# A change to a kernel

A Trainium2 kernel in raw Bass. Each change is traced through the code before it is run; then its result is given, and at the end why.

## The inputs

From the reference program:

~~~python
D_MODEL = 1024
BATCH = 1
SEQ = 1024
DEPTH = 1
CHUNK = 64
GDN_DK = 128
GDN_DV = 128
GDN_HEADS = D_MODEL // GDN_DV
GDN_QK_W = GDN_HEADS * GDN_DK
GDN_V_W = GDN_HEADS * GDN_DV
GDN_CONV = 4
GDN_CONV_W = 2 * GDN_QK_W + GDN_V_W
L2_EPS = 1e-6
RMS_EPS = 1e-6
SWA_HEAD_DIM = 64
SWA_Q_HEADS = D_MODEL // SWA_HEAD_DIM
SWA_KV_HEADS = 2
SWA_GROUP = SWA_Q_HEADS // SWA_KV_HEADS
SWA_Q_W = SWA_Q_HEADS * SWA_HEAD_DIM
SWA_KV_W = SWA_KV_HEADS * SWA_HEAD_DIM
WINDOW = 128
WIN_CHUNKS = WINDOW // CHUNK
N_BUCKETS = 32
MAX_DISTANCE = 128
PROJ_SIZES = (GDN_CONV_W, GDN_V_W, GDN_HEADS, GDN_HEADS, SWA_Q_W, SWA_KV_W, SWA_KV_W, D_MODEL, D_MODEL)
PROJ_WIDTH = sum(PROJ_SIZES)
N_GROUPS = 4
EXPERTS_PER_GROUP = 8
N_EXPERTS = N_GROUPS * EXPERTS_PER_GROUP
TOP_K = 2
EXPERT_FF = D_MODEL // 2
EXPERT_BLOCK = 256
LN_EPS = 1e-5
DEEPNORM_ALPHA = (2 * DEPTH) ** 0.25
DEEPNORM_BETA = (8 * DEPTH) ** -0.25
kernel_name = 'hybrid_gdn_swa_sink_hmoe_deepnorm_block'
~~~

The reference program's inputs, by name, type and shape:

~~~text
x: float32 [1, 1024, 1024]
c: float32 [1, 1024]
ln_in_g: float32 [1024]
ln_in_b: float32 [1024]
rel_bias: float32 [32, 16]
w_ada: float32 [1, 1024, 6144]
b_ada: float32 [1, 6144]
w_in: float32 [1, 1024, 7440]
conv_w: float32 [1, 4, 3072]
a_log: float32 [1, 8]
dt_bias: float32 [1, 8]
gdn_norm_w: float32 [1, 128]
sinks: float32 [1, 16]
w_out: float32 [1, 1024, 1024]
ln1_g: float32 [1, 1024]
ln1_b: float32 [1, 1024]
w_group: float32 [1, 1024, 4]
b_group: float32 [1, 4]
w_router: float32 [1, 1024, 32]
b_router: float32 [1, 32]
w_gate: float32 [1, 32, 1024, 512]
w_up: float32 [1, 32, 1024, 512]
w_down: float32 [1, 32, 512, 1024]
ln2_g: float32 [1, 1024]
ln2_b: float32 [1, 1024]
~~~

## The kernel

This version passes the check below. Parts that the changes do not touch are left out, as marked.

~~~python
from contextlib import ExitStack
import numpy as np
import concourse.bass as bass
from concourse import mybir
F32 = mybir.dt.float32
F16 = mybir.dt.float16
U32 = mybir.dt.uint32
I32 = mybir.dt.int32
ALU = mybir.AluOpType
ACT = mybir.ActivationFunctionType
X = mybir.AxisListType.X
P = 128
# ... lines 13 to 16 left out
CHUNK = 64
H = 8
# ... lines 19 to 22 left out
LEVELS = 6
# ... lines 24 to 38 left out
for _name, _w in (("ident", P), ("ones", P), ("cum", P), ("chunk_ones", P), ("half", 2 * P), ("ident_chunk", CHUNK), ("mask_t", CHUNK),
                  ("mask_s", CHUNK), ("level", LEVELS * CHUNK), ("before", P), ("iota", P), ("token", 2 * TC),
# ... lines 41 to 57 left out
def constants():
# ... lines 59 to 70 left out
    put("ident_chunk", (ic == jc) * 1.0)
    put("mask_t", np.where(jc >= ic, 0.0, -BIG))
    put("mask_s", np.where(ic > jc, 0.0, -BIG))
    put("level", np.concatenate([((ic >> (k + 1) == jc >> (k + 1)) & ((ic >> k) % 2 == 1) & ((jc >> k) % 2 == 0)) * 1.0
                                 for k in range(LEVELS)], 1))
# ... lines 76 to 101 left out
class Memory:
# ... lines 103 to 113 left out
    def const(self, name, rows=P):
        a, w = CONST[name]
        return self.table[0:rows, a:a + w]
# ... lines 117 to 156 left out
        last = pe.matmul(m.ps[:, 2 * j + half, :], m.gate16[n % 2][:, j, wp, k, :], m.u[:, up, k, half * 512:half * 512 + 512],
                         start=(t == 0), stop=(t == 3 * KC - 1))
    if end == 6 * KC:
        last.then_inc(m.gate_mm, 1)
def prepare(nc, m, a):
# ... lines 162 to 164 left out
    with ExitStack() as ctx:
# ... lines 166 to 192 left out
        ps = m.ps
# ... lines 194 to 216 left out
        def _(pe):
            pe.wait_ge(table_in, 16)
            pe.wait_ge(vecs_in, 32)
            pe.transpose(ps[:, 0, 0:VEC_N], vec_rows[:], m.const("ident")[0:VEC_N, 0:VEC_N])
            pe.transpose(ps[:, 0, VEC_N:VEC_N + 96], conv_rows[:], m.const("ident")[0:96, 0:96]).then_inc(vecs_t, 1)
# ... lines 222 to 228 left out
            def columns(n):
                pe.wait_ge(row_ok[n], 1)
                for j in range(4 * n, 4 * n + 4):
                    last = pe.transpose(ps[:, 6, j:j + 1], ada_row[0:1, j * P:(j + 1) * P], m.const("ident")[0:1, 0:1])
                last.then_inc(cols_mm, 1)
            def turn(n):
# ... lines 235 to 237 left out
                for c in range(4):
                    last = pe.transpose(ps[:, 2 + n % 4, c * P:(c + 1) * P], x[:, 4 * half + c, k * P:(k + 1) * P], m.const("ident"))
# ... lines 240 to 258 left out
            for j in range(KC):
                last = pe.matmul(ps[:, 6, KC + j:KC + j + 1], part[:, j * P:(j + 1) * P], m.const("ones")[:, 0:1], start=True, stop=True)
# ... lines 261 to 264 left out
            for n in range(4, 2 * KC):
                turn(n)
                keys(n - 4)
                if n == 8:
                    pe.wait_ge(rel_in, 16)
                    pe.wait_ge(rest_in, 16)
                    pe.matmul(ps[0:QH, 7, 0:320], rel[:], m.const("one_hot", BUCKETS), start=True, stop=True).then_inc(bias_mm, 1)
# ... lines 272 to 359 left out
def attention(nc, m, a):
# ... lines 361 to 366 left out
    with ExitStack() as ctx:
# ... lines 368 to 384 left out
        ps, sinks = m.ps, m.small[:, 16:32]
# ... lines 386 to 398 left out
        def _(pe):
# ... lines 400 to 440 left out
            def turn(t):
# ... lines 442 to 444 left out
                for h in range(4):
                    for s in range(2):
                        at = (h % 2) * 2 * P + s * P
                        last = pe.transpose(ps[:, 4 + h // 2, at:at + P], pr[:, t % 2, h, s * P:(s + 1) * P], m.const("ident"))
# ... lines 449 to 532 left out
        def _(dve):
# ... lines 534 to 582 left out
            step(nc.vector.tensor_tensor(bias[:], bias[:], m.const("window").rearrange("p (o j) -> p o j", o=1).to_broadcast([P, QH, KEYS]), ALU.add))
# ... lines 584 to 593 left out
def project(nc, m, a):
# ... lines 595 to 600 left out
    with ExitStack() as ctx:
# ... lines 602 to 610 left out
        rows = m.o[:, 6:8, :]
# ... lines 612 to 634 left out
        ps = m.ps
# ... lines 636 to 642 left out
        def _(sp):
# ... lines 644 to 663 left out
            sp.dma_start(rows[:, 0, :], a["ln_in_g"].rearrange("(o d) -> o d", o=1).to_broadcast([P, D])).then_inc(rows_in, 16)
            sp.dma_start(rows[:, 1, :], a["ln_in_b"].rearrange("(o d) -> o d", o=1).to_broadcast([P, D])).then_inc(rows_in, 16)
# ... lines 666 to 702 left out
        def _(pe):
# ... lines 704 to 714 left out
            def extras(p):
                if p in KEYED:
# ... lines 717 to 719 left out
                    for b in range(2):
                        for half in range(2):
                            last = pe.matmul(ps[0:1, 4 + 2 * b + half, :], m.const("ones")[:, 0:1], sq[:, b, half * 512:half * 512 + 512],
                                             start=True, stop=True)
                    last.then_inc(ssq_mm, 1)
                for n in ADA_AT.get(p, ()):
# ... lines 726 to 734 left out
                    pe.matmul(ps[0:1, ada_bank(n), :], m.const("ones")[:, 0:1], part[:, n % 2, :], start=True, stop=True).then_inc(ada_mm, 1)
                if p == 8:
                    pe.wait_ge(g_ok, 1)
                    for n, lhs in enumerate((m.const("cum"), m.const("chunk_ones"), m.const("half")[:, 0:P], m.const("half")[:, P:])):
                        last = pe.matmul(ps[:, 7, n * 64:(n + 1) * 64], lhs, tab[:, :, G, :], start=True, stop=True)
                    last.then_inc(sums_mm, 1)
                if p == 9:
                    pe.wait_ge(ada_ok, 6)
                    pe.wait_ge(tab_ok, 1)
                    pe.transpose(ps[0:TC * H, 5, 0:P], sc[:, 3].rearrange("p c h -> p (c h)"), m.const("ident")).then_inc(gc_t, 1)
                    pe.wait_ge(ssq_in, 16)
                    pe.transpose(ps[:, 6, 0:TC * H], ssq_rows[:], m.const("ident")[0:TC * H, 0:TC * H]).then_inc(ssq_t, 1)
# ... lines 747 to 816 left out
        def _(dve):
# ... lines 818 to 896 left out
            def residual(c):
                if c == 0:
                    dve.wait_ge(rows_in, 32)
                    step(nc.vector.tensor_scalar(rows[:], rows[:], ALPHA, None, ALU.mult))
                    step.settle()
                for h in range(2):
                    dve.wait_ge(z_in[h], 16 * (c + 1))
                    step(nc.vector.tensor_scalar(z[:, h, :], z[:, h, :], m.ln_mv[:, c, 0:1], m.ln_rstd[:, c:c + 1], ALU.subtract, ALU.mult))
                    step.settle()
                    step(nc.vector.tensor_tensor(z[:, h, :], z[:, h, :], rows[:, 0, h * 512:h * 512 + 512], ALU.mult))
                    step.settle()
                    nc.vector.tensor_tensor(z[:, h, :], z[:, h, :], rows[:, 1, h * 512:h * 512 + 512], ALU.add).then_inc(z_ok, 1)
            for p in range(PAIRS):
                if 1 <= p < PAIRS - 1:
                    split_low(p + 1)
                if p in PARTIAL_AT:
                    partial(PARTIAL_AT[p])
                if 2 <= p < 2 + TC:
                    residual(p - 2)
                if p < PAIRS - 1:
                    convolve(p)
                if p == 3:
                    partial(3)
                for n in ADA_AT.get(p - 1, ()):
                    row(n)
                if p == 10:
                    key_scalars()
                if p == 5:
                    nc.vector.memset(eps[:], NORM_EPS).then_inc(eps_ok, 1)
                    softplus_arguments()
                if p == 7:
                    log_decays()
                if p == 9:
                    decay_sums()
        @block.gpsimd
        def _(pool):
            for p in range(POOLED):
                if 2 <= p < 2 + TC:
                    for h in range(2):
                        pool.wait_ge(z_ok, 2 * (p - 2) + h + 1)
                        pool.dma_start(res_view[:, p - 2, h * 512:h * 512 + 512], z[:, h, :]).then_inc(z_out[h], 16)
                if p - 1 in KEYED:
                    for b in range(2):
                        n = (p - 1 - KEYED[0]) * 2 + b
                        pool.wait_ge(ssq_ok, n + 1)
                        pool.dma_start(m.ssq_dram[n:n + 1, :], ssq[:]).then_inc(ssq_out[b], 16)
                if p == 9:
                    for b in range(2):
                        pool.wait_ge(ssq_out[b], 64)
                    pool.dma_start(ssq_rows[:], m.ssq_dram.rearrange("h (c p) -> (h c) p", p=P)).then_inc(ssq_in, 16)
                for b in range(2):
                    n = p * 2 + b
                    pool.wait_ge(silu_ok, n + 1)
                    pool.dma_start(m.qkv_dram[n], silu[:, p % 2, b, :]).then_inc(stored[p % 2][b], 16)
                for n in ADA_AT.get(p - 1, ()):
                    pool.wait_ge(ada_ok, n + 1)
                    pool.dma_start(ada_flat[:, 2 * D + n * 512:2 * D + (n + 1) * 512], row_piece(n)).then_inc(ada_out[n % 2], 16)
            for b in range(2):
                pool.wait_ge(ssq_out[b], 16 * 4)
                pool.wait_ge(z_out[b], 16 * TC)
                pool.wait_ge(ada_out[b], 16 * 3)
def delta_rule(nc, m, a):
    with ExitStack() as ctx:
        tiles = m.tiles
        gb = m.gb
        eg = m.yb[:, 0:2, :].rearrange("p s (h t) -> p s h t", h=H)
        wide = lambda name: m.sb(name, [P, H, P], ctx=ctx)
        chunked = lambda name: m.sb(name, [P, H, CHUNK], ctx=ctx)
        xs, ds_, dt_, ln = chunked("decay_steps"), chunked("decay_s"), chunked("decay_t"), chunked("minus_lower")
        cm, at = m.sb("level_parts", [P, 2, H, CHUNK], ctx=ctx), m.sb("attention_t", [P, 2, H, CHUNK], ctx=ctx)
        t_, tt, nsb, ttb, ttw = chunked("inverse"), chunked("inverse_t"), chunked("level_product"), chunked("inverse_t_beta"), chunked("inverse_t_gc")
        vt, kt, kd, u, vn = wide("v_rows"), wide("k_rows"), wide("k_decayed"), wide("u_rows"), wide("v_new")
        s_, sg, orow = wide("state"), wide("state_decayed"), wide("output_rows")
        wq = m.sb("w_and_q", [P, 2, H, P], ctx=ctx)
        tab, egl = m.tab, m.egl
        G, GC, NBETA, EKD, BG, BETA = range(6)
        sems = {n: m.sem("delta_" + n) for n in (
            "x_ok ds_ok dt_ok scaled_ok kk_mm qk_mm "
            "ln_ok cm_ok t0_ok tt_mm tt0_ok n_mm n_ok x_mm tt_ok t_ok at_ok tok_mm v_ok k_ok kd_ok ttb_ok ttw_ok u_mm u_ok w_mm w_ok "
            "qg_ok sg_ok v_mm vn_ok dstate_mm s_ok o_mm o_row_ok o_t o_ok dve").split()}
        S = lambda name: sems[name]
        qkv_in = m.tile_in
        gb_in, eg_in = m.gb_in, [m.sem(f"delta_eg_in{side}") for side in range(2)]
        LAST_PAIR = 11
        raw, acc = m.raw, m.o[:, 0:2, :]
        last_silu = m.o[:, 4:6, :]
        conv = m.vecs[:, VEC_N:].rearrange("p (t n) -> p t n", t=4)
# ... lines 984 to 989 stand in the diff
        heads = lambda g: slice(4 * g, 4 * g + 4)
        at8 = lambda h: slice(h * CHUNK, (h + 1) * CHUNK)
        at4 = lambda h, half=0: slice(half * 256 + (h % 4) * CHUNK, half * 256 + (h % 4 + 1) * CHUNK)
        wide4 = lambda h: slice((h % 4) * P, (h % 4 + 1) * P)
        qkv = m.qkv_dram.rearrange("n p t -> p n t")
        gc_view = m.gc_dram.rearrange("(c h) x t -> c h x t", c=TC)
        col = lambda c, j, hs=slice(0, H): tab[:, c, j, hs].rearrange("p (h o) -> p h o", o=1)
        scalars = lambda c, j, n: col(c, j).to_broadcast([P, H, n])
        over = lambda name, k=0: m.const(name)[:, k * CHUNK:(k + 1) * CHUNK].rearrange("p (o t) -> p o t", o=1).to_broadcast([P, H, CHUNK])
        LAST = TC - 1
        block = ctx.enter_context(nc.Block())
        @block.sync
        def _(sp):
            def load_queries_keys(c):
                if c >= 2:
                    sp.wait_ge(S("tok_mm"), 2 * (c - 1))
                    sp.wait_ge(S("qg_ok"), c - 1)
                sp.dma_start(tiles[:, c % 2, 0:2 * H], qkv[:, 0:2 * H, c * P:(c + 1) * P]).then_inc(qkv_in[c % 2], 16)
            def load_values(c):
                sp.dma_start(tiles[:, c % 2, 2 * H:], qkv[:, 2 * H:, c * P:(c + 1) * P]).then_inc(v_in[c % 2], 16)
            def load_decays(c):
                if c >= 2:
                    sp.wait_ge(S("x_ok"), c - 1)
                    sp.wait_ge(S("qg_ok"), c - 1)
                if c >= 1:
                    for s in range(2):
                        sp.dma_start(gb[rows[s], c % 2], gc_view[c:c + 1, :, 0, rows[s]].to_broadcast([CHUNK, H, CHUNK])).then_inc(gb_in[c % 2], 16)
                sp.dma_start(eg[:, c % 2], gc_view[c:c + 1, :, 1, :].to_broadcast([P, H, P])).then_inc(eg_in[c % 2], 16)
            load_decays(0)
            load_decays(1)
            for b in range(2):
                sp.wait_ge(m.silu_ok, 2 * LAST_PAIR + b + 1)
                sp.dma_start(m.qkv_dram[2 * LAST_PAIR + b], last_silu[:, b, :]).then_inc(m.late_out, 16)
            sp.wait_ge(m.late_out, 16 * 6)
            load_values(0)
            load_values(1)
            for c in range(2, TC):
                load_decays(c)
                load_queries_keys(c)
                load_values(c)
                if c == 2:
                    load_gates(m, a, sp, 0)
        @block.tensor
        def _(pe):
            def similarities(c):
                side = c % 2
                pe.wait_ge(qkv_in[side], (c // 2 + 1) * 16)
                if c >= 1:
                    pe.wait_ge(S("tt_ok"), c * 10)
                    pe.wait_ge(S("t_ok"), c * 8)
                for b, first, signal in ((2, 8, "kk_mm"), (3, 0, "qk_mm")):
                    for h in range(H):
                        for r in rows:
                            last = pe.matmul(ps[r, b, at8(h)], tiles[:, side, 8 + h, r], tiles[:, side, first + h, r], start=True, stop=True)
                    last.then_inc(S(signal), 1)
            def solutions(c):
                pe.wait_ge(S("ttb_ok"), c + 1)
                pe.wait_ge(S("v_ok"), c + 1)
                for h in range(H):
                    for r in rows:
                        last = pe.matmul(ps[r, 4 + h // 4, wide4(h)], ttb[r, h, :], vt[r, h, :], start=True, stop=True)
                last.then_inc(S("u_mm"), 1)
                pe.wait_ge(S("ttw_ok"), c + 1)
                pe.wait_ge(S("k_ok"), c + 1)
                pe.wait_ge(S("kd_ok"), c + 1)
                for h in range(H):
                    for s, r in enumerate(rows):
                        last = pe.matmul(ps[:, 6 + s, at8(h)], kt[r, h, :], ttw[r, h, :], start=True, stop=True)
                last.then_inc(S("w_mm"), 1)
            def turn(c):
                pe.wait_ge(S("t0_ok"), c + 1)
                if c >= 1:
# ... lines 1062 to 1069 stand in the diff
                for g in range(2):
                    if k == 1:
                        pe.wait_ge(S("tt0_ok"), c * 2 + g + 1)
# ... lines 1073 to 1080 stand in the diff
                    pe.wait_ge(S("at_ok"), c + 1)
                for g in range(2):
                    pe.wait_ge(S("n_ok"), c * 10 + 2 * (k - 1) + g + 1)
# ... lines 1084 to 1095 stand in the diff
                if c >= 1:
                    pe.wait_ge(S("s_ok"), c * 2 + 1)
                for h in range(H):
                    last = pe.transpose(ps[:, 4 + h // 4, wide4(h)], tiles[:, c % 2, 16 + h, :], m.const("ident"))
                last.then_inc(S("tok_mm"), 1)
            def key_rows(c):
                if c >= 1:
                    pe.wait_ge(S("o_ok"), c)
                for h in range(H):
                    last = pe.transpose(ps[:, 6 + h // 4, wide4(h)], tiles[:, c % 2, 8 + h, :], m.const("ident"))
                last.then_inc(S("tok_mm"), 1)
            def turn_output(c):
                pe.wait_ge(S("o_row_ok"), c * 2 + 2)
                for h in range(H):
                    last = pe.transpose(ps[:, 6 + h // 4, wide4(h)], orow[:, h, :], m.const("ident"))
                last.then_inc(S("o_t"), 1)
            def read_state(c, s):
                if s == 0:
                    pe.wait_ge(S("u_ok"), c + 1)
                    pe.wait_ge(S("w_ok"), c + 1)
                    pe.wait_ge(S("qg_ok"), c + 1)
                pe.wait_ge(S("s_ok"), c * 2 + s + 1)
                for h in range(H):
                    last = pe.matmul(ps[:, 4 + 2 * s + h // 4, wide4(h)], wq[:, s, h, :], s_[:, h, :], start=(h % 4 == 0), stop=False,
                                     skip_group_check=True)
                    if h % 4 == 3:
                        last.then_inc(S("v_mm"), 1)
            def write_state(c, s):
                r = rows[s]
                pe.wait_ge(S("vn_ok"), c * 2 + s + 1)
                if not (c == LAST and s == 1):
                    if s == 1:
                        pe.wait_ge(S("o_row_ok"), c * 2 + 1)
                    for h in range(H):
                        last = pe.matmul(ps[:, 6 - 2 * s + h // 4, wide4(h)], kd[r, h, :], vn[r, h, :], start=True, stop=True)
                    last.then_inc(S("dstate_mm"), 1)
                for h in range(H):
                    last = pe.matmul(ps[rows[1 - s], 4 + 2 * s + h // 4, wide4(h)], at[r, c % 2, h, :], vn[r, h, :], start=False, stop=True,
                                     skip_group_check=True)
                last.then_inc(S("o_mm"), 1)
            for c in range(TC):
                similarities(c)
                if c >= 1:
                    solutions(c - 1)
                turn(c)
                if c >= 1:
                    read_state(c - 1, 0)
                level(c, 1)
                if c >= 1:
                    write_state(c - 1, 0)
                level(c, 2)
                if c >= 1:
                    read_state(c - 1, 1)
                level(c, 3)
                if c >= 1:
                    write_state(c - 1, 1)
                level(c, 4)
                if c >= 1:
                    turn_output(c - 1)
                if c >= 1:
                    value_rows(c)
                level(c, 5)
                if c == 0:
                    value_rows(c)
                key_rows(c)
            solutions(LAST)
            pe.wait_ge(m.gate_lo, 3)
            pe.wait_ge(S("tt_ok"), TC * 10)
            for s in range(2):
                gate_products(nc, m, pe, 0, 0, 24 * s, 24 * s + 12)
                read_state(LAST, s)
                gate_products(nc, m, pe, 0, 0, 24 * s + 12, 24 * s + 24)
                write_state(LAST, s)
            turn_output(LAST)
        @block.scalar
        def _(act):
            def decays(c):
                act.wait_ge(S("x_ok"), c + 1)
                nc.scalar.activation(ds_[:], ds_[:], ACT.Exp).then_inc(S("ds_ok"), 1)
                nc.scalar.activation(dt_[:], dt_[:], ACT.Exp).then_inc(S("dt_ok"), 1)
            def solutions(c):
                act.wait_ge(S("u_mm"), c + 1)
                for g in range(2):
                    last = nc.scalar.activation(u[:, heads(g), :], ps4(4 + g), ACT.Identity)
                last.then_inc(S("u_ok"), 1)
                act.wait_ge(S("w_mm"), c + 1)
                for s in range(2):
                    last = nc.scalar.activation(wq[:, s, :, rows[s]], ps8(6 + s), ACT.Identity)
                last.then_inc(S("w_ok"), 1)
            def turn(c):
                for g in range(2):
                    act.wait_ge(S("tt_mm"), c * 2 + g + 1)
                    nc.scalar.activation(tt[:, heads(g), :], part4(g, 0), ACT.Identity).then_inc(S("tt0_ok"), 1)
            def level(c, k):
                for g in range(2):
                    act.wait_ge(S("n_mm"), c * 10 + 2 * (k - 1) + g + 1)
                    nc.scalar.activation(nsb[:, heads(g), :], part4(g, 0), ACT.Identity).then_inc(S("n_ok"), 1)
            def token_rows(c):
                for n, (dst, b, signal) in enumerate(((vt, 4, "v_ok"), (kt, 6, "k_ok"))):
                    act.wait_ge(S("tok_mm"), c * 2 + n + 1)
                    if n == 1:
                        act.wait_ge(S("kd_ok"), c + 1)
                    for g in range(2):
                        last = nc.scalar.activation(dst[:, heads(g), :], ps4(b + g), ACT.Identity)
                    last.then_inc(S(signal), 1)
            def output_rows(c, s):
                r = rows[1 - s]
                act.wait_ge(S("o_mm"), c * 2 + s + 1)
                nc.scalar.activation(orow[r].rearrange("p (b h) t -> p b (h t)", b=2), ps[r, 4 + 2 * s:6 + 2 * s, :], ACT.Identity
                                     ).then_inc(S("o_row_ok"), 1)
            def output(c):
                act.wait_ge(S("o_t"), c + 1)
                turned = ps[:, 6:8, :].rearrange("p b (h t) -> p (b h) t", h=4)
                for s in range(2):
                    last = nc.scalar.activation(m.o[:, :, c * P + s * CHUNK:c * P + (s + 1) * CHUNK], turned[:, :, rows[1 - s]], ACT.Identity)
                last.then_inc(S("o_ok"), 1)
            def last_rows(b):
                act.wait_ge(m.conv_ok, 2 * LAST_PAIR + b + 1)
                nc.scalar.activation(last_silu[:, b, :], acc[:, b, :], ACT.Silu).then_inc(m.silu_ok, 1)
            decays(0)
            for c in range(TC):
                if c >= 1:
                    solutions(c - 1)
                turn(c)
                for k in range(1, 5):
                    level(c, k)
                    if c == 0 and k in (1, 4):
                        last_rows(k // 4)
                    if c == LAST - 1 and k < 4:
                        split_gates_high(nc, m, act, 0, slice(k - 1, k))
                    if c >= 1 and k % 2 == 0:
                        output_rows(c - 1, k // 2 - 1)
                if c < LAST:
                    decays(c + 1)
                level(c, 5)
                if c >= 1:
                    output(c - 1)
                token_rows(c)
            solutions(LAST)
            for s in range(2):
                output_rows(LAST, s)
            output(LAST)
        @block.vector
        def _(dve):
            step = Steps(dve, S("dve"))
            nc.vector.memset(s_[:], 0.0).then_inc(S("s_ok"), 1)
            def decays(c):
                dve.wait_ge(gb_in[c % 2], 32 * (c // 2 + 1))
                step(nc.vector.tensor_tensor(xs[:], scalars(c, GC, CHUNK), gb[:, c % 2], ALU.subtract))
                step.settle()
                step(nc.vector.tensor_tensor(ds_[:], xs[:], over("mask_s"), ALU.min))
                nc.vector.scalar_tensor_tensor(dt_[:], xs[:], -1.0, over("mask_t"), ALU.mult, ALU.min).then_inc(S("x_ok"), 1)
            def scale_decays(c):
                dve.wait_ge(S("ds_ok"), c + 1)
                nc.vector.tensor_tensor(ds_[:], ds_[:], scalars(c, NBETA, CHUNK), ALU.mult).then_inc(S("scaled_ok"), 1)
            def part(c, k):
                if k >= 3:
                    dve.wait_ge(S("n_mm"), c * 10 + 2 * (k - 2))
                nc.vector.tensor_tensor(cm[:, k % 2], ln[:], over("level", k), ALU.mult).then_inc(S("cm_ok"), 1)
            def lower(c):
                dve.wait_ge(S("scaled_ok"), c + 1)
                dve.wait_ge(S("kk_mm"), c + 1)
                nc.vector.tensor_tensor(ln[:], ps8(2), ds_[:], ALU.mult).then_inc(S("ln_ok"), 1)
# ... lines 1259 to 1265 stand in the diff
                if c >= 2:
                    dve.wait_ge(S("o_mm"), 2 * (c - 1))
                nc.vector.tensor_tensor(at[:, c % 2], ps8(3), dt_[:], ALU.mult).then_inc(S("at_ok"), 1)
            def level(c, k):
                if k < LEVELS - 1:
                    if k == 1:
                        dve.wait_ge(S("t0_ok"), c + 1)
# ... lines 1273 to 1281 stand in the diff
                    last = nc.vector.tensor_tensor(kd[:, heads(g), :], ps4(6 + g), col(c, EKD, heads(g)).to_broadcast([P, 4, P]), ALU.mult)
                last.then_inc(S("kd_ok"), 1)
            def scale_inverse(c):
                dve.wait_ge(S("tt_ok"), c * 10 + 10)
                nc.vector.tensor_tensor(ttb[:], tt[:], scalars(c, BETA, CHUNK), ALU.mult).then_inc(S("ttb_ok"), 1)
                nc.vector.tensor_tensor(ttw[:], tt[:], scalars(c, BG, CHUNK), ALU.mult).then_inc(S("ttw_ok"), 1)
            def new_values(c, s):
                r = rows[s]
                for g in range(2):
                    dve.wait_ge(S("v_mm"), c * 4 + 2 * s + g + 1)
                    last = nc.vector.tensor_tensor(vn[r, heads(g), :], u[r, heads(g), :], ps[r, 4 + 2 * s + g, :].rearrange("p (h t) -> p h t", h=4), ALU.subtract)
                last.then_inc(S("vn_ok"), 1)
            def new_state(c, s):
                dve.wait_ge(S("dstate_mm"), c * 2 + s + 1)
                dve.wait_ge(S("sg_ok"), c * 2 + s + 1)
                for g in range(2):
                    last = nc.vector.tensor_tensor(s_[:, heads(g), :], ps4(6 - 2 * s + g), sg[:, heads(g), :], ALU.add)
                last.then_inc(S("s_ok"), 1)
            def convolve_last(b, t):
                n = 2 * LAST_PAIR + b
                last = nc.vector.scalar_tensor_tensor(acc[:, b, :], raw[:, b, 1 + t:1 + t + T], conv[:, t, n:n + 1],
                                                      acc[:, b, :], ALU.mult, ALU.add)
                if t < 2:
                    step(last)
                    step.settle()
                else:
                    last.then_inc(m.conv_ok, 1)
            decays(0)
            scale_decays(0)
            for c in range(TC):
                lower(c)
                if c == 0:
                    for t in range(3):
                        convolve_last(0, t)
                if c >= 1:
                    new_values(c - 1, 0)
                level(c, 1)
                if c == LAST - 1:
                    split_gates_low(nc, m, dve, 0, slice(0, 1))
                if c >= 1:
                    new_state(c - 1, 0)
                if c == 0:
                    convolve_last(1, 0)
                level(c, 2)
                if c == 0:
                    convolve_last(1, 1)
                if c == LAST - 1:
                    split_gates_low(nc, m, dve, 0, slice(1, 2))
                if c >= 1:
                    new_values(c - 1, 1)
                level(c, 3)
                if c == 0:
                    convolve_last(1, 2)
                if c == LAST - 1:
                    split_gates_low(nc, m, dve, 0, slice(2, 3))
                if c < LAST:
                    decays(c + 1)
                if c >= 1:
                    new_state(c - 1, 1)
                level(c, 4)
                level(c, 5)
                scale_inverse(c)
                decayed_keys(c)
                if c < LAST:
                    scale_decays(c + 1)
            new_values(LAST, 0)
            new_state(LAST, 0)
            new_values(LAST, 1)
        @block.gpsimd
        def _(pool):
            def state(c, s):
                pool.wait_ge(S("s_ok"), c * 2 + s + 1)
                g = egl[:, s, c, :].rearrange("p (h o) -> p h o", o=1)
                nc.gpsimd.tensor_tensor(sg[:], s_[:], g.to_broadcast([P, H, P]), ALU.mult).then_inc(S("sg_ok"), 1)
            def queries(c):
                pool.wait_ge(eg_in[c % 2], (c // 2 + 1) * 16)
                pool.wait_ge(qkv_in[c % 2], (c // 2 + 1) * 16)
                if c >= 1:
                    pool.wait_ge(S("dstate_mm"), c * 2)
                for s, r in enumerate(rows):
                    last = nc.gpsimd.tensor_tensor(wq[:, s, :, rows[1 - s]], tiles[:, c % 2, 0:H, r], eg[:, c % 2, :, r], ALU.mult)
                last.then_inc(S("qg_ok"), 1)
            pool.wait_ge(S("n_ok"), 4)
# ... lines 1365 to 1370 left out
def merge(nc, m, a):
    LAST = H - 1
    with ExitStack() as ctx:
# ... lines 1374 to 1405 left out
        ps = m.ps
# ... lines 1407 to 1460 left out
        def _(pe):
            def norms(n):
# ... lines 1463 to 1465 left out
                for half in range(2):
                    last = pe.matmul(ps[:, 6 + half, :], m.const("ones"), sq[:, half * 512:half * 512 + 512], start=True, stop=True)
# ... lines 1468 to 1488 left out
            def turn(c):
# ... lines 1490 to 1492 left out
                for k in range(KC):
                    last = pe.transpose(ps[:, 4 + k // 4, (k % 4) * P:(k % 4 + 1) * P], un[:, c % 2, k * P:(k + 1) * P], m.const("ident"))
# ... lines 1495 to 1667 left out
def route(nc, m, a):
    with ExitStack() as ctx:
# ... lines 1670 to 1699 left out
        ps = m.ps
        gl, el = m.logits[:, :, 0:GROUPS], m.logits[:, :, GROUPS:]
        iota = m.const("iota")
        b3 = lambda ap, n: ap.rearrange("p (c o) -> p c o", o=1).to_broadcast([P, ap.shape[1], n])
        over = lambda ap, n: ap.rearrange("p (o e) -> p o e", o=1).to_broadcast([P, n, ap.shape[1]])
# ... lines 1705 to 1715 left out
        def _(pe):
# ... lines 1717 to 1727 left out
            pe.matmul(ps[:, 3, 0:E + 1], nblk_row[:], m.const("before", E)[:, 0:E + 1], start=True, stop=True).then_inc(end_mm, 1)
# ... lines 1729 to 1734 left out
        def _(act):
            nc.scalar.activation(m.ident[:], m.const("ident"), ACT.Identity)
            nc.scalar.activation(m.ident16[:], m.const("ident"), ACT.Identity)
            nc.scalar.copy(before16[:], m.const("before"))
            nc.scalar.copy(ones16[:], m.const("ones")).then_inc(halves, 1)
# ... lines 1740 to 1758 left out
        def _(dve):
# ... lines 1760 to 1763 left out
            tt, ts, stt, red = nc.vector.tensor_tensor, nc.vector.tensor_scalar, nc.vector.scalar_tensor_tensor, nc.vector.tensor_reduce
            def first_max(values, n, top, work, index, onehot):
                then(red(top, values, X, ALU.max))
                then(tt(work, values, b3(top, n), ALU.is_equal))
                then(stt(work, work, -256.0, over(iota[:, 0:n], TC), ALU.mult, ALU.add))
                then(red(index, work, X, ALU.min))
                then(tt(onehot, work, index.rearrange("p (c o) -> p c o", o=1).to_broadcast([P, TC, n]), ALU.is_equal))
            first_max(gl, GROUPS, v[:, 0], g4[:, 0], v[:, 11], g4[:, 1])
            step(tt(g4[:, 2], gl, b3(v[:, 0], GROUPS), ALU.subtract))
# ... lines 1773 to 1775 left out
            then(tt(e32[:, 0].rearrange("p c (g e) -> p c g e", g=GROUPS), el.rearrange("p c (g e) -> p c g e", g=GROUPS),
# ... lines 1777 to 1782 left out
            then(tt(v[:, 4], v[:, 2], v[:, 1], ALU.subtract))
# ... lines 1784 to 1786 left out
            then(tt(cmp8[:], m.const("fill", E), ps[0:E, 1, 0:1].to_broadcast([E, 8]), ALU.is_lt))
# ... lines 1788 to 1792 left out
            then(tt(v[:, 3], v[:, 3], v[:, 6], ALU.mult))
            then(nc.vector.reciprocal(w2[:, :, 0], v[:, 3]))
            step(tt(w2[:, :, 1], w2[:, :, 0], v[:, 5], ALU.mult))
# ... lines 1796 to 1799 left out
            then(stt(e32[:, 3], ranks, float(P), over(cnt[:], TC), ALU.is_ge, ALU.mult))
            then(tt(e32[:, 3], e32[:, 3], ranks, ALU.add))
            then(tt(e32[:, 0:2].rearrange("p k c e -> p k (c e)"), oh[:].rearrange("p k c e -> p k (c e)"),
                    over(e32[:, 3].rearrange("p c e -> p (c e)"), 2), ALU.mult))
# ... lines 1804 to 1811 left out
            for n in range(0, 2 * TC, 4):
                g = slice(n, n + 4)
                tt(eqb[:, g, :], over(iota[:, 0:NB], 4), b3(blk_f[:, g], NB), ALU.is_equal).then_inc(equal, 1)
                step(tt(lhs[:, g, :], over(iota, 4), b3(slot_f[:, g], P), ALU.is_equal))
                dve.wait_ge(equal, n // 4 + 1)
                step.settle()
                tt(rhs[:, g, 0, :], eqb[:, g, :], b3(m.const("token")[:, g], NB), ALU.mult).then_inc(pairs, 1)
# ... lines 1819 to 1823 left out
            step(tt(m.slot_token[:], empty[:], second[:], ALU.subtract))
# ... lines 1825 to 1829 left out
            then(tt(cmpe[:], b3(iota[:, 0:NB - E], E), over(end, NB - E), ALU.is_ge))
            then(red(bx[:, 0, :], cmpe[:], X, ALU.add))
            then(ts(bx[:, 0, :], bx[:, 0, :], float(E - 1), None, ALU.min))
            then(tt(bx[:, 1, :], end[:, E - 1:E].to_broadcast([P, NB - E]), iota[:, 0:NB - E], ALU.is_gt))
# ... lines 1834 to 1849 left out
def experts(nc, m, a, out):
    RING = 4
    HALF = KC // 2
    with ExitStack() as ctx:
# ... lines 1854 to 1866 left out
        S = lambda n: sems[n]
        y_stored = [m.sem("moe_y_stored0"), m.sem("moe_y_stored1")]
        sp_turns, pool_turns = m.sem("moe_sp_turns"), m.sem("moe_pool_turns")
        ps = m.ps
# ... lines 1871 to 1875 left out
        rows = m.tail_rows
# ... lines 1877 to 2153 left out
        def _(dve):
# ... lines 2155 to 2206 left out
            def sums(c):
                zc, yc = m.z1[:, c, :], gated[:, c % 2, :]
                dve.wait_ge(added, c + 1)
                nc.vector.tensor_tensor(yc.rearrange("p (h n) -> p h n", h=2), ps[:, 2 * (c % 4):2 * (c % 4) + 2, :],
                                        rows[:, 2, :].rearrange("p (h n) -> p h n", h=2), ALU.mult).then_inc(sum_used, 1)
# ... lines 2212 to 2220 left out
            def scale(c):
                dve.wait_ge(unit_ok, c + 1)
                step(nc.vector.tensor_tensor(res[:, c % 3, :], res[:, c % 3, :], rows[:, 0, :], ALU.mult))
                step.settle()
                nc.vector.tensor_tensor(res[:, c % 3, :], res[:, c % 3, :], rows[:, 1, :], ALU.add).then_inc(res_ok, 1)
# ... lines 2226 to 2233 left out
def build(nc, a, out):
    with ExitStack() as ctx:
        m = Memory(nc, ctx)
        m.ps = ctx.enter_context(nc.psum_tensor("ps", [P, 8, 512], F32))
# ... lines 2238 to 2255 left out
        with ExitStack() as mid:
# ... lines 2257 to 2295 left out
            m.tail_rows = tail.enter_context(nc.sbuf_tensor("ln2_gate2_rows", [P, 3, D], F32, side="right"))
# ... lines 2297 to 2324 left out
~~~

## The check

Each version is built for the chip and then run in the instruction-level simulator with its race detector on. The run must end, and the outputs must be finite and agree with the reference within bounds. A version can fail by a data race, a semaphore race, a deadlock, NaN or inf, wrong values, a read of memory that it has not written, or a refusal by the build. The simulator fills memory that was never written with NaN and refuses most reads of bytes that still belong to an earlier tile. The race detector takes semaphore waits and drains, with what follows from them, as order. Queue order serves between TensorE's matmuls and transposes, except in the row-tile case below; on another engine it does not order a compute instruction's write after an earlier compute instruction's read, whatever the distance. It also counts as data races, when nothing orders them, two engines on one PSUM bank and 32-partition quadrant, reads included; two matmuls from different row tiles of one tiling mode into one bank and quadrant; and two Pool instructions in which different Q7 cores both read or both write the same 16 partitions, the cores being counted from each operand's start partition. A wait on an engine's compute instruction covers its earlier compute instructions. Most reads of SBUF or PSUM bytes last written under another tensor's name are refused, padding included.

## Change 1, to the kernel above

~~~diff
--- before.py
+++ after.py
@@ -984,6 +984,7 @@
         v_in = [m.sem(f"delta_v_in{side}") for side in range(2)]
         ps = m.ps
         rows = [slice(0, CHUNK), slice(CHUNK, P)]
+        crossed = [(rows[0], rows[1]), (rows[1], rows[0])]
         ps4 = lambda b: ps[:, b, :].rearrange("p (h t) -> p h t", h=4)
         ps8 = lambda b: ps[:, b, :].rearrange("p (h t) -> p h t", h=H)
         part4 = lambda b, half: ps[:, b, half * 256:half * 256 + 256].rearrange("p (h t) -> p h t", h=4)
@@ -1062,8 +1063,8 @@
                     pe.wait_ge(S("n_ok"), c * 10)
                 for g in range(2):
                     for h in range(4 * g, 4 * g + 4):
-                        for r in rows:
-                            last = pe.matmul(ps[r, g, at4(h)], t_[r, h, :], m.const("ident_chunk")[r, :], start=True, stop=True)
+                        for r, q in crossed:
+                            last = pe.matmul(ps[r, g, at4(h)], t_[q, h, :], m.const("ident_chunk")[q, :], start=True, stop=True)
                     last.then_inc(S("tt_mm"), 1)
             def level(c, k):
                 pe.wait_ge(S("cm_ok"), c * 5 + k)
@@ -1073,8 +1074,8 @@
                     else:
                         pe.wait_ge(S("tt_ok"), c * 10 + 2 * (k - 2) + g + 1)
                     for h in range(4 * g, 4 * g + 4):
-                        for r in rows:
-                            last = pe.matmul(ps[r, g, at4(h)], cm[r, k % 2, h, :], tt[r, h, :], start=True, stop=True)
+                        for r, q in crossed:
+                            last = pe.matmul(ps[q, g, at4(h)], cm[r, k % 2, h, :], tt[r, h, :], start=True, stop=True)
                     last.then_inc(S("n_mm"), 1)
                 if k == 1:
                     pe.wait_ge(S("ln_ok"), c + 1)
@@ -1084,12 +1085,11 @@
                     if k > 1:
                         pe.wait_ge(S("t_ok"), c * 8 + 2 * (k - 2) + g + 1)
                     for h in range(4 * g, 4 * g + 4):
-                        for r in rows:
-                            last = pe.matmul(ps[r, 2 + g, at4(h)], t_[r, h, :], nsb[r, h, :], start=True, stop=True)
-                    if k < LEVELS - 1:
-                        for h in range(4 * g, 4 * g + 4):
-                            for r in rows:
-                                last = pe.matmul(ps[r, 2 + g, at4(h, 1)], nsb[r, h, :], t_[r, h, :], start=True, stop=True)
+                        for r, q in crossed:
+                            last = pe.matmul(ps[r, 2, at4(h, g)], t_[q, h, :], nsb[q, h, :], start=True, stop=True)
+                        if k < LEVELS - 1:
+                            for r, q in crossed:
+                                last = pe.matmul(ps[q, 3, at4(h, g)], nsb[q, h, :], t_[q, h, :], start=True, stop=True)
                     last.then_inc(S("x_mm"), 1)
             def value_rows(c):
                 pe.wait_ge(v_in[c % 2], (c // 2 + 1) * 16)
@@ -1259,7 +1259,9 @@
                 dve.wait_ge(S("ln_ok"), c + 1)
                 step(nc.vector.tensor_tensor(cm[:, 0], ln[:], over("level", 0), ALU.mult))
                 step.settle()
-                nc.vector.tensor_tensor(t_[:], cm[:, 0], over("ident_chunk"), ALU.add).then_inc(S("t0_ok"), 1)
+                for r, q in crossed:
+                    last = nc.vector.tensor_tensor(t_[q], cm[r, 0], over("ident_chunk")[r], ALU.add)
+                last.then_inc(S("t0_ok"), 1)
                 part(c, 1)
                 dve.wait_ge(S("qk_mm"), c + 1)
                 dve.wait_ge(S("dt_ok"), c + 1)
@@ -1273,9 +1275,9 @@
                     part(c, k + 1)
                 for g in range(2):
                     dve.wait_ge(S("x_mm"), c * 10 + 2 * (k - 1) + g + 1)
-                    nc.vector.tensor_tensor(tt[:, heads(g), :], part4(2 + g, 0), tt[:, heads(g), :], ALU.add).then_inc(S("tt_ok"), 1)
+                    nc.vector.tensor_tensor(tt[:, heads(g), :], part4(2, g), tt[:, heads(g), :], ALU.add).then_inc(S("tt_ok"), 1)
                     if k < LEVELS - 1:
-                        nc.vector.tensor_tensor(t_[:, heads(g), :], part4(2 + g, 1), t_[:, heads(g), :], ALU.add).then_inc(S("t_ok"), 1)
+                        nc.vector.tensor_tensor(t_[:, heads(g), :], part4(3, g), t_[:, heads(g), :], ALU.add).then_inc(S("t_ok"), 1)
             def decayed_keys(c):
                 dve.wait_ge(S("tok_mm"), c * 2 + 2)
                 for g in range(2):
~~~

### Trace

1. The hunks, in order.
- Hunk 1 adds `crossed`, the pairs (r, q) = (0:64, 64:128) and (64:128, 0:64).
- Hunk 2, PE `turn`: operands `t_` and `ident_chunk` move to partitions q; the output stays `ps[r, g, at4(h)]`; `tt_mm` is unchanged.
- Hunk 3, PE `level`, first product: operands stay at r, the output moves to `ps[q, g, at4(h)]`; `n_mm` is unchanged.
- Hunk 4, PE `level`, second products: outputs move from bank `2 + g` (halves 0 and 1) to bank 2 and bank 3 at half g, interleaved per head; `x_mm` still rises once per g.
- Hunk 5, DVE `lower`: `t_` is written by two 64-partition instructions, `t_[q]` from `cm[r, 0]`; `t0_ok` rides on the second.
- Hunk 6, DVE `level`: reads `part4(2, g)` and `part4(3, g)` in place of `part4(2 + g, 0)` and `part4(2 + g, 1)`.

2. Values under the crossing. Call the chunk on partitions 0:64 A and the other B.
- `lower` puts T of A into `t_[64:128]` and T of B into `t_[0:64]`.
- `turn` with r = 0:64 reads `t_[64:128]` (A) and writes its transpose to `ps[0:64]`, so `tt` stays uncrossed. `ident_chunk` is already read at both halves in the passing code.
- The first product of A, `cm[0:64]`ᵀ·`tt[0:64]`, lands at `ps[64:128]`, so `nsb` is crossed like `t_`.
- `ps[r, 2]` = `t_[q]`ᵀ·`nsb[q]` belongs to chunk r and is added to the uncrossed `tt`.
- `ps[q, 3]` = `nsb[q]`ᵀ·`t_[q]` is added to the crossed `t_`.
- Columns: `at4(5, 1)` is 256 + 64 = 320:384, head slot 1 of `part4(2, 1)` (256:512), and the destination is `heads(1)`.
The arithmetic is the same as before.

3. Semaphore counts. Per chunk `tt_mm` rises 2, `n_mm` 10, `x_mm` 10, `tt_ok` 10, `t_ok` 8, `t0_ok` 1, all as in the passing version. No wait was removed with the old `if k < LEVELS - 1` block, which held matmuls only. No wait can be met by a different increment, and no cycle is added.

4. Legality of hunk 5. Both inputs, `cm[r, 0]` and `over("ident_chunk")[r]`, start on the same partition (0, then 64); only the output starts elsewhere. The Trainium skill, "VectorE: DVE Perf Modes", states that the hang and the refusal concern two SBUF inputs starting in different quadrants, which this pair avoids. On a 64-partition output shifted by 64 partitions from its inputs, the Trainium skill does not say; that stays an open build risk. The matmuls take both operands from one start partition, 0 or 64, and outputs start at 0 or 64, which are legal tile positions.

5. Ordering of hunk 5. `step.settle()` precedes both reads of `cm[:, 0]`. A wait on the second instruction covers the first, so `t0_ok` >= c + 1 in PE `turn` covers all 128 partitions of `t_`. Every byte of `t_` is written before its first read.

6. Row tiles in `turn`. For each h, row tile 64 writes `ps[0:64, g]` and row tile 0 writes `ps[64:128, g]`: one bank, different quadrants, no clash inside the loop. The earlier writers of banks 0 and 1 are the first products of `level(c - 1, 5)`, where row tile 0 wrote `ps[64:128]` and row tile 64 wrote `ps[0:64]`. The assignment matches, and `n_ok` >= c * 10 orders it besides.

7. Row tiles in bank 2. `similarities` runs its matmuls with 128-partition operands, another tiling. In `level`, `ps[0:64, 2]` always comes from row tile 64 and `ps[64:128, 2]` from row tile 0. Bank 3 has `ps[q, 3]` from row tile q every time. Each bank and quadrant keeps a single row tile. The hand-over from the kk and qk reads stays closed by `ln_ok` and `at_ok` at k = 1.

8. Engines on banks 2 and 3, chunk 0, k = 1. In the passing code group 0 owned bank 2 and group 1 owned bank 3, so DVE read one bank while PE filled the other. Does anything keep them apart now?
- PE g = 0 waits `n_ok` >= 1, writes bank 2 columns 0:256 and bank 3 columns 0:256 on all 128 partitions, then raises `x_mm` to 1.
- PE g = 1 waits `pe.wait_ge(S("n_ok"), c * 10 + 2 * (k - 1) + g + 1)`, that is `n_ok` >= 2, and no `t_ok` since k = 1. It writes `ps[r, 2, at4(h, 1)]`, columns 256:512, and bank 3 alike.
- DVE g = 0 waits `x_mm` >= 1, then reads `part4(2, 0)` and `part4(3, 0)` on all 128 partitions.
- `n_ok` = 2 comes from ACT after `n_mm` >= 2, which PE raised before these products; it carries no news of DVE's level-1 reads.
- DVE's wait at 1 covers only group 0's matmuls, not group 1's.
So PE's group 1 writes and DVE's group 0 reads meet in bank 2 and bank 3, quadrants 0 to 3, with no order in either direction. The Trainium skill, "PSUM — Partial Sum Buffer", states that disjoint columns of one bank and quadrant still collide when two engines are involved. The check counts this as a data race.

9. A middle trip, c = 0, k = 3. PE g = 1 waits `n_ok` >= 6 and `t_ok` >= 2·1 + 1 + 1 = 4, the last increment of level 2. DVE's level-3 group 0 reads raise `tt_ok` to 5 and `t_ok` to 5, which PE does not wait for. The same overlap recurs. PE g = 0 of this level waits `t_ok` >= 3, but the first products earlier waited `tt_ok` >= 4 only; DVE's read of `part4(3, 1)` of level 2 raises `t_ok` to 4, so PE's write of bank 3 half 0 is also unordered against that read.

10. The last level, k = 5. Only bank 2 is written. PE g = 1 waits `n_ok` >= 10 and `t_ok` >= 8; DVE's read of `part4(2, 0)` follows `x_mm` >= 9 and raises `tt_ok` to 9, unwaited. Bank 2 is shared again, and so on for every chunk up to LAST.

11. Banks 0 and 1. `turn` and the first products still use bank g, read by ACT through `part4(g, 0)` after `tt_mm` or `n_mm`, so the groups remain in separate banks. No tensor was added, so space is unchanged.

12. Weighing. Values, counts, written bytes and row tiles close in steps 2 to 7 and 11. The shifted DVE output of step 4 is a possible refusal, with no stated rule against it in the printed lines. The missing order of step 8 holds on every schedule and is first met at chunk 0, level 1: PE writing banks 2 and 3 for group 1 while DVE reads them for group 0. The forecast is a PSUM bank conflict reported as a data race.

Verdict before the run: it fails with a data race (chance of passing: 3 in 100).

### Result

The version failed with a data race.

~~~text
PsumBankConflict: PSUM bank conflict (core 0): DVE READ(ps) and the earlier PE WRITE(ps) both use PSUM bank 2, partitions 0-31, and nothing orders them: the earlier instruction is PE instruction #2634 and engine DVE is only synchronized with PE instructions through #2625.
Prior Instruction I-5431 :  PE Matmult out=[dt.float32@ps_set+1408:[[4096, 64], [1, 64]]] in=[dt.float32@level_product_set+33152:[[512, 64], [1, 64]], dt.float32@inverse_set+33152:[[512, 64], [1, 64]]] start_tensor_calc=True stop_tensor_calc=True tile_size=(64, 64) tile_position=(64, 0) 
Current Instruction I-9252 : DVE TensorTensor wait:S[delta_x_mm]>=1 out=[dt.float32@inverse_t_set:[[512, 128], [1, 256]]] in=[dt.float32@ps_set+1024:[[4096, 128], [1, 256]], dt.float32@inverse_t_set:[[512, 128], [1, 256]]] op=AluOpType.add  update:S[delta_tt_ok]++1
~~~

## Trying a fix

Step 8 found it. `ps_set+1408` is bank 2 column 384, `at4(6, 1)` of group 1, and PE #2634 writes it. DVE reads `part4(2, 0)` at `ps_set+1024`, and `S[delta_x_mm]>=1` reaches only #2625. Step 9 names the reverse gap. Both directions need waits spanning both groups.

~~~diff
--- before.py
+++ after.py
@@ -1084,5 +1084,5 @@
                     pe.wait_ge(S("n_ok"), c * 10 + 2 * (k - 1) + g + 1)
                     if k > 1:
-                        pe.wait_ge(S("t_ok"), c * 8 + 2 * (k - 2) + g + 1)
+                        pe.wait_ge(S("t_ok"), c * 8 + 2 * (k - 1))
                     for h in range(4 * g, 4 * g + 4):
                         for r, q in crossed:
@@ -1275,5 +1275,5 @@
                     part(c, k + 1)
                 for g in range(2):
-                    dve.wait_ge(S("x_mm"), c * 10 + 2 * (k - 1) + g + 1)
+                    dve.wait_ge(S("x_mm"), c * 10 + 2 * k)
                     nc.vector.tensor_tensor(tt[:, heads(g), :], part4(2, g), tt[:, heads(g), :], ALU.add).then_inc(S("tt_ok"), 1)
                     if k < LEVELS - 1:
~~~

DVE now reads banks 2 and 3 only after both groups' products of the level. PE refills them only after the previous level's last `t_ok`, which also covers the earlier `tt_ok` reads. At k = 1, `ln_ok`, `at_ok` and the waits in `similarities` close the hand-over. Counts are unchanged, and each wait needs only work issued earlier, so no deadlock arises. The remaining risk is a hidden fault in the crossed row tiles or the shifted output. Chance of passing: 88 in 100.

The patched version passed the check.

The run confirms the two waits together; neither was tested alone, and the patched version was not run on a chip. It cures the fault by real order. It gives up the overlap of one group's second products with DVE's reads of the other. The cause's "spanning both groups" changes the PE wait only for g = 0: for g = 1, `c * 8 + 2 * (k - 2) + g + 1` already equals `c * 8 + 2 * (k - 1)`.

## Why change 1 failed

The rule comes from the Trainium skill, "PSUM — Partial Sum Buffer": two engines on one bank and quadrant collide even at disjoint columns. The original kernel was protected by giving each group its own bank, `2 + g`.

A chip would be harmed: by the same skill page, when the accesses overlap in time the run reports `PSUM_COLLISION` and colliding reads mostly return wrong data (not run).

The trace in hindsight. Step 8 decided it, and it holds. The result settles the build doubt of step 4: the build accepted the DVE write `t_[q]` from inputs at r, and the patched version keeps it and passes; its behaviour on a chip is not run. The message names only bank 2; the bank 3 clashes of steps 8 and 9 and the overlap of step 10 follow from the code, not from a run. Step 2 rested on the partly left-out definition of `ident_chunk`, and step 5 on the left-out `Steps`.

To carry over. When a change repacks matmul outputs so that two pipelined groups share a PSUM bank at different columns, list for each bank and quadrant who writes and who reads it, and check that a wait orders one group's TensorE writes against the other group's evacuation, in both directions. Disjoint columns give no protection.
